# A change to a kernel

A Trainium2 kernel in raw Bass. Each change is traced through the code before it is run; then its result is given, and at the end why.

## The inputs

From the reference program:

~~~python
D_MODEL = 1024
BATCH = 1
SEQ = 256
DEPTH = 2
CHUNK = 64
EPS = 1e-6
N_A = DEPTH // 2
N_B = DEPTH - N_A
A_CHUNK = 128
A_DFF = 2 * D_MODEL
A_GROUPS = 8
A_GROUP_DIM = A_DFF // A_GROUPS
B_HEADS = 16
B_HEAD_DIM = D_MODEL // B_HEADS
N_LEFT_CHUNKS = 8
BAND = (N_LEFT_CHUNKS + 1) * CHUNK
MAX_REL = 256
ATTN_SCALE = B_HEAD_DIM ** -0.5
NEG_INF = -1e30
FFN_HIDDEN = -(-8 * D_MODEL // (3 * 256)) * 256
CONV_CH = D_MODEL // 4
CONV_WIDTH = 31
MOBA_HEADS = 4
MOBA_HEAD_DIM = D_MODEL // 16
MOBA_WIDTH = MOBA_HEADS * MOBA_HEAD_DIM
MOBA_BLOCK = 256
MOBA_TOPK = 3
MOBA_Q_CHUNK = 64
GLA_HEADS = 4
GLA_WIDTH = D_MODEL // 2
GLA_DV = GLA_WIDTH // GLA_HEADS
GLA_DK = GLA_DV // 2
GLA_GATE_RANK = 16
GLA_TAU = 16.0
GLA_CHUNK = 32
MIX_WIDTH = CONV_CH + MOBA_WIDTH + GLA_WIDTH
D_FF = 2816
FFN_CONV_WIDTH = 3
NORM_EPS = 1e-6
NEG_INF_2 = -1e30
COL_A = 2 * CONV_CH
COL_B = 3 * MOBA_WIDTH
COL_C_Q = GLA_HEADS * GLA_DK
COL_C_K = GLA_HEADS * GLA_DK
COL_C_V = GLA_WIDTH
def setup_inputs(seed=0):
    out = dict(first_inputs(seed))
    for name, value in second_inputs(seed + 1).items():
        if name != "x":
            out[name + "_2"] = value
    return out
def setup_inputs(seed=0):
    import zlib
    import numpy as np
    out = dict(_drawn_inputs(seed))
    spreads = {}
    factors = {'a_sgu_norm': 4.077,
     'kv_norm': 6.094,
     'b_norm': 8.0,
     'b_rel_bias': 3.802,
     'conv_b_2': 2.864,
     'conv_ln_b_2': 6.536,
     'ffn_conv_b_2': 3.083}
    for name, (base, spread) in spreads.items():
        noise = np.random.default_rng([zlib.crc32(name.encode()), seed]).standard_normal(out[name].shape)
        drawn = base * np.exp(spread * noise) if base else spread * noise
        out[name] = __import__('jax').numpy.asarray(drawn.astype(out[name].dtype))
    for name, factor in factors.items():
        out[name] = (out[name] * factor).astype(out[name].dtype)
    return out
~~~

## The kernel

This version passes the check below. Parts that the changes do not touch are left out, as marked.

~~~python
from contextlib import ExitStack
import numpy as np
import concourse.bass as bass
from concourse import mybir
P = 128
F32 = mybir.dt.float32
F32R = mybir.dt.float32r
U32 = mybir.dt.uint32
ALU = mybir.AluOpType
ACT = mybir.ActivationFunctionType
AX = mybir.AxisListType
D = 1024
SEQ = 256
M = SEQ // P
# ... lines 15 to 20 left out
HEADS, DH = 16, 64
# ... lines 22 to 24 left out
CONV_CH, TAPS = 256, 31
GH, DK, DV = 4, 64, 128
GCH = 32
NCH = SEQ // GCH
# ... lines 29 to 44 left out
POOL_TAPS = 20
# ... lines 46 to 51 left out
def two_blocks_kernel(nc, x_in, stream, cols, bs_col, ws_t, gs_row, fin_row, fin2_row, rel_rows, ffn_cw,
                      conv_w, conv_ln, moba_g, gla_g, gate_w, gate_b, gate_in, out):
    ctx = ExitStack()
    with ctx:
# ... lines 56 to 94 left out
        cln = const("cln", [2, 2, 2])
        mog = const("mog", [2, 2])
        glg = const("glg", [2, 4])
        stat = const("stat", [320])
        bnst = const("bnst", [2, 8])
        mvv = const("mvv", [2, 2])
# ... lines 101 to 123 left out
        cacc = at("cacc", [2, SEQ], o_sc + 576)
# ... lines 125 to 131 left out
        rs = at("rs", [M, 512], o_sc + 4160)
# ... lines 133 to 139 left out
        ycs = at("ycs", [2, SEQ], o_sc + 8256)
# ... lines 141 to 153 left out
        cvn = at("cvn", [M, 256], o_sb + 1152)
        og = at("og", [M, 512], o_sb + 1664)
# ... lines 156 to 158 left out
        cacc2 = at("cacc2", [SEQ], o_sb + 3200)
        acc = [ctx.enter_context(nc.psum_tensor(f"acc{i}", [P, 512], F32)) for i in range(4)]
        tb = [ctx.enter_context(nc.psum_tensor(f"tb{i}", [P, 512], F32)) for i in range(4)]
# ... lines 162 to 176 left out
        t_s, t_sb, t_mx, t_p, t_rd, t_pt, t_ptc, t_o, t_on = (
# ... lines 178 to 185 left out
        x_ltr, x_bn, x_ag, x_lms, x_lr, x_nrm, x_btr, x_sl = (
            sem("conv_ln_" + n) for n in ("transposed", "stats", "mean", "var", "rstd", "normed", "back", "silu"))
        x_ev = sem("mix_kept")
# ... lines 189 to 194 left out
        x_at0, x_A, x_Am, x_dS, x_St, x_o, x_oc = (
            sem("gla_" + n) for n in ("masked_zeroed", "scores", "scores_masked", "state_inc", "state", "o", "o_kept"))
        x_osq, x_oss, x_oms, x_or, x_on, x_ytr, x_yg, x_yh, x_yl = (
            sem("head_" + n) for n in ("squared", "summed", "meaned", "rms", "normed", "y_transposed", "y_gained",
                                       "y_hi", "y_lo"))
        x_on2 = sem("head_gated")
        x_mtr, x_mcp = sem("moba_transposed"), sem("moba_kept")
        x_pm, x_pa, x_tap1 = sem("conv_pool_product"), sem("conv_pool_sum"), sem("conv_tap_second")
# ... lines 203 to 211 left out
        STATS = {0: 0, 1: 1, 2: 2, 3: 3, 4: 5, 5: 6, 6: 7, 7: 8}
# ... lines 213 to 260 left out
        def _(pool):
# ... lines 262 to 277 left out
            def root(r):
                pool.wait_ge(n_sq, 2 * r + 2)
                pool.tensor_scalar(ssq(r, 0, 2), ssq(r, 0, 2), 1.0 / D, EPS, ALU.mult, ALU.add).then_inc(n_ms, 1)
                pool.wait_ge(n_ms, r + 1)
                pool.tensor_tensor(stat[:, 2 * r:2 * r + 2], ssq(r, 0, 2), mhalf[:, 0:2], ALU.pow).then_inc(n_r, 1)
# ... lines 283 to 289 left out
            pool.tensor_scalar(stat[:, 66:68], stat[:, 64:66], 1.0 / DFF_A, EPS, ALU.mult, ALU.add).then_inc(a_ms, 1)
            pool.wait_ge(a_ms, 1)
            pool.tensor_tensor(stat[:, 68:70], stat[:, 66:68], mhalf[:, 0:2], ALU.pow).then_inc(a_r, 1)
            root(1)
            root(2)
            for c in range(HEADS // 2):
# ... lines 296 to 298 left out
                if c >= 2:
                    pool.wait_ge(t_sb, 2 * (c - 2) + 2)
# ... lines 301 to 305 left out
            pool.dma_start(frow[:, :], fin_row.to_broadcast([P, D])).then_inc(f_row, 16)
            root(FIN1)
            root(5)
            def head_root(l, i, w):
                pool.wait_ge(x_oss, 2 * l + i + 1)
                pool.tensor_scalar(stat[:, 80 + 8 * i:88 + 8 * i], stat[:, 96 + 8 * i:104 + 8 * i], 1.0 / w, EPS,
                                   ALU.mult, ALU.add).then_inc(x_oms, 1)
                pool.wait_ge(x_oms, 2 * l + i + 1)
                pool.tensor_tensor(stat[:, 112 + 8 * i:120 + 8 * i], stat[:, 80 + 8 * i:88 + 8 * i], mhalf[:, 0:8],
                                   ALU.pow).then_inc(x_or, 1)
            for l in range(2):
# ... lines 317 to 320 left out
                pool.memset(hpad[:, :, 0:TAPS - 1], 0.0).then_inc(x_pad, 1)
# ... lines 322 to 325 left out
                for i in range(POOL_TAPS):
                    dst = ptap if i else cacc2
                    if i > 1:
                        pool.wait_ge(x_pa, (POOL_TAPS - 1) * l + i - 1)
                    pool.tensor_scalar(dst[:, :], hpad[:, 1, i:i + SEQ], cw[:, l, 1, i:i + 1], None,
                                       ALU.mult).then_inc(x_pm, 1)
# ... lines 332 to 342 stand in the diff
                    pool.wait_ge(f_lo, 2 * CTF)
                    pool.dma_start(frow[:, :], fin2_row.to_broadcast([P, D])).then_inc(f_row, 16)
                root(7 + 2 * l)
        @block.scalar
        def _(act):
            act.dma_start(gcol[:, :, :], cols).then_inc(gains_loaded, 16)
            act.dma_start(ws_sb[:, :, :], ws_t).then_inc(consts_loaded, 16)
            act.dma_start(gs_sb[:, :], gs_row.to_broadcast([P, DFF_A])).then_inc(consts_loaded, 16)
# ... lines 351 to 353 left out
            act.dma_start(cln[:, :, :, :], conv_ln).then_inc(consts_loaded, 16)
            act.dma_start(mog[:, :, :], moba_g).then_inc(consts_loaded, 16)
            act.dma_start(glg[:, :, :], gla_g).then_inc(consts_loaded, 16)
            def hi(U, t=0):
                if U >= TOTAL:
                    return
                s = U % SLOTS
                act.wait_ge(raw_ready[s], 16 * (U // SLOTS + 1) + 16 * t)
                if U >= SLOTS:
                    act.wait_ge(unit_used, U - SLOTS + 1 + 4 * t)
                act.activation(whi[:, s, :], raw[:, s, :], ACT.Copy).then_inc(hi_ready, 1)
            def norm_hi(k, q):
                m, c = divmod(q, 2)
                act.wait_ge(n_gm, 4 * k + q + 1)
                act.activation(xth[:, 4 * c:4 * c + 4, m * P:(m + 1) * P],
                               (xg0 if k == 0 else xg)[:, q, :].rearrange("p (k t) -> p k t", t=P),
                               ACT.Copy).then_inc(n_hi, 1)
# ... lines 371 to 389 left out
            def gmlp_act(j):
                for m in range(M):
# ... lines 392 to 400 left out
                    act.activation(o, pair_bank(j + PAIR_IN, m)[:, :], ACT.Gelu, scale=rms(0, m)).then_inc(a_ev, 1)
                if j < 4:
                    for m in range(M):
# ... lines 404 to 406 left out
                        act.activation(junk0[:, 0:512], v_a[:, m, 512 * j:512 * j + 512], ACT.Square,
                                       accum_out=stat[:, 128 + 4 * m + j:129 + 4 * m + j]).then_inc(a_vsq, 1)
            def spatial_keep(m):
                for b in range(4):
                    act.wait_ge(a_sp, 4 * m + b + 1)
                    act.activation(v_a[:, m, 512 * b:512 * b + 512], tb[b][:, :], ACT.Copy).then_inc(a_spc, 1)
# ... lines 413 to 440 left out
            def glu(e, U0, C0, k, pair):
                def silu(j, t=0):
                    for m in range(M):
# ... lines 444 to 446 left out
                        act.activation(sg[:, j % 2, m, :], pair_bank(j + pair, m)[:, 0:256], ACT.Silu,
                                       scale=rms(STATS[k], m)).then_inc(g_silu, 1)
                def keep(j, t=0):
                    act.wait_ge(g_tr, CTF * e + j + 1 + 2 * t)
                    act.activation(yth[:, bass.ds((2 * j + 4 * t) * SEQ, 512)], tb[j % 2][:, :], ACT.Copy).then_inc(g_hi, 1)
# ... lines 452 to 476 left out
            def kvq_keep(j):
                for m in range(M):
# ... lines 479 to 489 left out
                    act.activation(o, pair_bank(j + PAIR_KVQ, m)[:, :], ACT.Copy, scale=rms(STATS[2], m)).then_inc(k_ev, 1)
# ... lines 491 to 497 left out
            def heads(h0, n, sb, pt, s0, banks):
                def keep(i):
                    h = h0 + i
                    act.wait_ge(t_pt, h + 1)
                    if i >= 2:
                        act.wait_ge(t_o, h - 1)
                    act.activation(pt[:, i % 2, :], banks[i % 2][:, 0:384], ACT.Copy).then_inc(t_ptc, 1)
                def exp(i):
                    h = h0 + i
                    for m in range(M):
                        act.wait_ge(t_mx, 2 * h + m + 1)
                        w = sb[:, i % 2, 0:P] if m == 0 else sb[:, i % 2, P:3 * P]
                        act.activation(w, w, ACT.Exp, bias=stat[:, s0 + 2 * i + m:s0 + 2 * i + m + 1],
                                       accum_out=stat[:, s0 + 2 * n + 2 * i + m:s0 + 2 * n + 2 * i + m + 1]
                                       ).then_inc(t_p, 1)
                return exp, keep
            h_exp, h_keep = heads(0, HEADS, sb1, pt1, 136, acc[2:4])
            for i in range(HEADS):
                h_exp(i)
                if i:
                    h_keep(i - 1)
            h_keep(HEADS - 1)
            for b in range(4):
                act.wait_ge(w_tr, b + 1)
                m, c = b % 2, b // 2
                act.activation(yth3[:, 8 + 4 * c:12 + 4 * c, m * P:(m + 1) * P],
                               tb[b][:, :].rearrange("p (k t) -> p k t", t=P), ACT.Copy).then_inc(w_hi, 1)
# ... lines 525 to 533 left out
            for l in range(2):
# ... lines 535 to 540 left out
                act.activation(ginh[:, :], gin[:, :], ACT.Copy).then_inc(x_gh, 1)
                hi(U0 + 3)
                act.wait_ge(n_r, r + 1)
                for m in range(M):
                    wait_group(act, C0, U0 + 2, m)
                    act.activation(sgc[:, m, :], pair_bank(pair, m)[:, 256:512], ACT.Sigmoid,
                                   scale=rms(r, m)).then_inc(x_sig, 1)
                act.wait_ge(x_g16, l + 1)
                for m in range(M):
                    act.activation(g16[:, m, :], tb[0][:, RANK * m:RANK * m + RANK], ACT.Copy,
                                   scale=rms(r, m)).then_inc(x_g16c, 1)
                hi(U0 + 4)
                act.wait_ge(x_gT, l + 1)
                act.activation(gT[0:RANK, :], tb[2][0:RANK, 0:SEQ], ACT.Copy).then_inc(x_gTc, 1)
                act.wait_ge(x_ctr, l + 1)
                act.wait_ge(x_pad, l + 1)
                act.activation(hpad[:, :, TAPS - 1:TAPS - 1 + SEQ], tb[1][:, :].rearrange("p (a t) -> p a t", t=SEQ),
                               ACT.Copy).then_inc(x_cpad, 1)
                hi(U0 + 5)
                act.wait_ge(x_lg, l + 1)
                tm = tmp[:, :, :].rearrange("p m c -> p (m c)")
                act.activation(tm, tb[3][:, :], ACT.Abs).then_inc(x_ab, 1)
                act.wait_ge(x_ab, l + 1)
# ... lines 564 to 571 stand in the diff
                act.wait_ge(n_lo, 4 * k + 4)
                keep(1, gqk)
                hi(U0 + 6)
                act.wait_ge(x_cs, l + 1)
                act.wait_ge(n_sq, 2 * r + 2)
                flat = [z[:, :, :].rearrange("p a t -> p (a t)") for z in (gG, eG, nG, dG)]
                act.activation(flat[0], tb[3][:, :], ACT.Copy).then_inc(x_G, 1)
                act.activation(flat[1], tb[3][:, :], ACT.Exp, scale=1.0 / TAU).then_inc(x_e1, 1)
                act.activation(flat[2], tb[3][:, :], ACT.Exp, scale=-1.0 / TAU).then_inc(x_e1, 1)
                hi(U0 + 7)
                act.wait_ge(x_gd, l + 1)
                act.activation(flat[3], flat[3], ACT.Exp, scale=1.0 / TAU).then_inc(x_e2, 1)
                keep(2, gv)
                hi(U0 + 8)
                act.wait_ge(x_kdtr, l + 1)
                act.activation(kdt[:, :, :].rearrange("p m c -> p (m c)"), tb[0][:, :], ACT.Copy).then_inc(x_kdc, 1)
                hi(U0 + 9)
                keep(3, mqk)
                hi(U0 + 10)
                act.wait_ge(x_mtr, 2 * l + 1)
                act.activation(mqT[:, :, :].rearrange("p a t -> p (a t)"), tb[1][:, :], ACT.Copy).then_inc(x_mcp, 1)
                act.wait_ge(x_mtr, 2 * l + 2)
                act.activation(mkT[:, :, :].rearrange("p a t -> p (a t)"), tb[2][:, :], ACT.Copy).then_inc(x_mcp, 1)
                keep(4, mv, 256)
# ... lines 596 to 626 stand in the diff
                act.activation(yth[:, 512:1024], xg[:, 0, :], ACT.Copy).then_inc(x_yh, 1)
                hi(U0 + 15)
                hi(U0 + 16)
                norm(k + 1)
                U1, C1, r1 = U0 + 15, C0 + 6, STATS[k + 1]
                def up_keep(j, t=0):
                    for m in range(M):
# ... lines 634 to 636 left out
                        act.activation(us[:, j % 2, m, :], pair_bank(j + pair, m)[:, :], ACT.Copy,
                                       scale=rms(r1, m)).then_inc(f_ev, 1)
                def tap2(j, t=0):
# ... lines 640 to 642 left out
                    for a in range(4):
                        c = 16 * j + 4 * a
                        o = act.activation(cv[:, j % 2, a, :], tb[2 * (j % 2) + a // 2][:, (a % 2) * SEQ:(a % 2 + 1) * SEQ],
                                           ACT.Identity, scale=fcw[:, l, bass.ds(c + 2 + 32 * t, 1)],
                                           bias=fcw[:, l, bass.ds(c + 3 + 32 * t, 1)])
                    o.then_inc(f_t0, 1)
                def fsilu(j, t=0):
                    act.wait_ge(f_t2, CTF * l + j + 1 + 2 * t)
                    act.activation(cv[:, j % 2, 0:2, :], cv[:, j % 2, 0:2, :], ACT.Silu).then_inc(f_si, 1)
                def fhi(j, t=0):
                    act.wait_ge(f_pr, CTF * l + j + 1 + 2 * t)
                    act.activation(yth[:, bass.ds((2 * j + 4 * t) * SEQ, 512)],
                                   pr[:, j % 2, :, :].rearrange("p a t -> p (a t)"), ACT.Copy).then_inc(f_hi, 1)
# ... lines 656 to 684 left out
        def _(dve):
            def lo(U, t=0):
# ... lines 687 to 690 left out
                dve.tensor_tensor(wlo[:, s, :], raw[:, s, :], whi[:, s, :], ALU.subtract).then_inc(lo_ready, 1)
            def add(k, q):
# ... lines 693 to 695 left out
                dve.tensor_tensor(xs, out_bank(OUT_PAIR[k], m, c)[:, :], xs, ALU.add).then_inc(n_add, 1)
# ... lines 697 to 776 left out
            def glu(e, U0, k, pair):
# ... lines 778 to 782 left out
                def keep(j, t=0):
                    dve.wait_ge(g_hi, CTF * e + j + 1 + 2 * t)
                    s = bass.ds((2 * j + 4 * t) * SEQ, 512)
                    dve.tensor_tensor(ytl[:, s], tb[j % 2][:, :], yth[:, s], ALU.subtract).then_inc(g_lo, 1)
# ... lines 787 to 818 left out
            def kq_copy(i):
                dst, c = (kT, i) if i < 2 else (qT, i - 2)
# ... lines 821 to 832 left out
            def heads(h0, n, sb, s0, bias, dst, s_banks, o_banks):
                scale = float(DH) ** -0.5
                def finish(i):
                    h = h0 + i
                    dve.wait_ge(t_p, 2 * h + 2)
                    rd = stat[:, s0 + 4 * n + 2 * i:s0 + 4 * n + 2 * i + 2]
                    dve.reciprocal(rd, stat[:, s0 + 2 * n + 2 * i:s0 + 2 * n + 2 * i + 2]).then_inc(t_rd, 1)
                    dve.wait_ge(t_rd, h + 1)
                    dve.wait_ge(t_o, h + 1)
                    dve.tensor_tensor(dst(i), o_banks[i % 2].rearrange("p (m d) -> p m d", d=DH),
                                      rd.unsqueeze(2).to_broadcast([P, M, DH]), ALU.mult).then_inc(t_on, 1)
                def begin(i):
                    h = h0 + i
                    dve.wait_ge(t_s, h + 1)
                    if i >= 2:
                        dve.wait_ge(t_pt, h - 1)
                    b = bias(i)
                    dve.scalar_tensor_tensor(sb[:, i % 2, 0:P], s_banks[i % 2][:, 0:P], scale, b[:, P:2 * P],
                                             ALU.mult, ALU.add)
                    dve.scalar_tensor_tensor(sb[:, i % 2, P:3 * P], s_banks[i % 2][:, P:3 * P], scale, b,
                                             ALU.mult, ALU.add).then_inc(t_sb, 1)
                    dve.wait_ge(t_sb, h + 1)
                    for m, w in enumerate((sb[:, i % 2, 0:P], sb[:, i % 2, P:3 * P])):
                        dve.tensor_reduce(stat[:, s0 + 2 * i + m:s0 + 2 * i + m + 1], w, AX.X, ALU.max,
                                          negate=True).then_inc(t_mx, 1)
                return begin, finish
# ... lines 859 to 862 left out
            begin, finish = heads(0, HEADS, sb1, 136, rel,
# ... lines 864 to 870 left out
            for b in range(4):
# ... lines 872 to 874 left out
                dve.tensor_tensor(ytl3[:, s[0], s[1]], tb[b][:, :].rearrange("p (k t) -> p k t", t=P),
                                  yth3[:, s[0], s[1]], ALU.subtract).then_inc(w_lo, 1)
# ... lines 877 to 880 left out
            def apply(r, e):
                dve.wait_ge(n_r, r + 1)
                dve.wait_ge(f_row, 16 * (e + 1))
                for m in range(M):
                    dve.scalar_tensor_tensor(x[:, m, :], x[:, m, :], rms(r, m), frow[:, :], ALU.mult,
                                             ALU.mult).then_inc(f_app, 1)
            for q in range(4):
                add(4, q)
            apply(FIN1, 0)
            norm(4)
            for l in range(2):
# ... lines 892 to 897 left out
                dve.tensor_tensor(ginl[:, :], gin[:, :], ginh[:, :], ALU.subtract).then_inc(x_gl, 1)
                lo(U0 + 3)
                for m in range(M):
                    dve.wait_ge(x_sig, 2 * l + m + 1)
                    dve.scalar_tensor_tensor(hc[:, m, :], pair_bank(pair, m)[:, 0:256], rms(r, m), sgc[:, m, :],
                                             ALU.mult, ALU.mult).then_inc(x_gated, 1)
                lo(U0 + 4)
                lo(U0 + 5)
                first = [(0, i) for i in range(TAPS)]
                second = [(1, i) for i in range(POOL_TAPS, TAPS)]
# ... lines 908 to 910 left out
                def taps(n0, n1):
                    for a, i in order[n0:n1]:
                        src = hpad[:, a, i:i + SEQ]
                        w = cw[:, l, a, i:i + 1]
                        i0, done, n = (0, x_tap, TAPS) if a == 0 else (POOL_TAPS, x_tap1, TAPS - POOL_TAPS + 1)
                        if i == i0:
                            dve.tensor_scalar(cacc[:, a, :], src, w, cw[:, l, a, TAPS:TAPS + 1], ALU.mult,
                                              ALU.add).then_inc(done, 1)
                        else:
                            dve.wait_ge(done, n * l + i - i0)
# ... lines 921 to 932 stand in the diff
                d4 = dG[:, :, :].rearrange("p a (n c) -> p (a n) c", c=GCH)
                dve.tensor_tensor(d4, g4[:, :, GCH - 1:GCH].to_broadcast([P, 2 * NCH, GCH]), g4,
                                  ALU.subtract).then_inc(x_gd, 1)
                dve.wait_ge(x_e1, 2 * l + 2)
                e4 = eG[:, :, :].rearrange("p a (n c) -> p a n c", c=GCH)
                dve.tensor_copy(dec[:, :, :], e4[:, :, :, GCH - 1]).then_inc(x_qg, 1)
                dve.wait_ge(x_qktr, 2 * l + 2)
                dve.wait_ge(x_qg, 3 * l + 1)
# ... lines 941 to 950 stand in the diff
                    dve.wait_ge(x_A, 2 * l + b + 1)
# ... lines 952 to 958 stand in the diff
                    if n:
                        dve.wait_ge(x_St, (NCH - 1) * l + n)
                    for a in range(2):
                        inc = tb[3 * (n % 2)][:, P * a:P * a + P]
                        if n == 0:
                            o = dve.tensor_copy(st_g[:, 0, a, :], inc)
                        else:
                            o = dve.scalar_tensor_tensor(st_g[:, n, a, :], st_g[:, n - 1, a, :], dec[:, a, n:n + 1],
# ... lines 967 to 1034 stand in the diff
                mof = mo[:, :, :].rearrange("p m c -> p (m c)")
                dve.wait_ge(t_on, HEADS + 4 * l + 4)
                dve.wait_ge(x_yg, 3 * l + 2)
                dve.tensor_tensor(msq[:, :, :].rearrange("p m c -> p (m c)"), mof, mof, ALU.mult).then_inc(x_osq, 1)
                dve.wait_ge(x_osq, 2 * l + 2)
                dve.tensor_reduce(stat[:, 104:112], msq[:, :, :].rearrange("p m (h d) -> p (m h) d", d=DH), AX.X,
                                  ALU.add).then_inc(x_oss, 1)
                lo(U0 + 14)
                dve.wait_ge(x_or, 2 * l + 2)
                m3 = mo[:, :, :].rearrange("p m (h d) -> p (m h) d", d=DH)
                dve.tensor_tensor(m3, m3, stat[:, 120:128].unsqueeze(2).to_broadcast([P, 8, DH]),
                                  ALU.mult).then_inc(x_on, 1)
                dve.wait_ge(x_ytr, 3 * l + 3)
                dve.tensor_tensor(xg[:, 0, :].rearrange("p (a t) -> p a t", t=SEQ),
                                  tb[0][:, :].rearrange("p (a t) -> p a t", t=SEQ),
                                  mog[:, l, :].unsqueeze(2).to_broadcast([P, 2, SEQ]), ALU.mult).then_inc(x_yg, 1)
                dve.wait_ge(x_yh, 4 * l + 4)
                dve.tensor_tensor(ytl[:, 512:1024], xg[:, 0, :], yth[:, 512:1024], ALU.subtract).then_inc(x_yl, 1)
# ... lines 1053 to 1056 left out
                def taps10(j, t=0):
                    dve.wait_ge(f_t0, CTF * l + j + 1 + 2 * t)
                    for tap, s in ((1, f_t1), (0, f_t2)):
                        back = 2 - tap
                        for a in range(4):
                            src = tb[2 * (j % 2) + a // 2][:, (a % 2) * SEQ:(a % 2 + 1) * SEQ - back]
                            dst = cv[:, j % 2, a, back:SEQ]
                            o = dve.scalar_tensor_tensor(dst, src, fcw[:, l, bass.ds(16 * j + 4 * a + tap + 32 * t, 1)],
                                                         dst, ALU.mult, ALU.add)
# ... lines 1066 to 1068 left out
                def product(j, t=0):
                    dve.wait_ge(f_si, CTF * l + j + 1 + 2 * t)
                    dve.tensor_tensor(pr[:, j % 2, :, :], cv[:, j % 2, 0:2, :], cv[:, j % 2, 2:4, :],
                                      ALU.mult).then_inc(f_pr, 1)
                def flo(j, t=0):
                    dve.wait_ge(f_hi, CTF * l + j + 1 + 2 * t)
                    s = bass.ds((2 * j + 4 * t) * SEQ, 512)
                    dve.tensor_tensor(ytl[:, s], pr[:, j % 2, :, :].rearrange("p a t -> p (a t)"), yth[:, s],
                                      ALU.subtract).then_inc(f_lo, 1)
# ... lines 1078 to 1105 left out
        def _(pe):
# ... lines 1107 to 1129 left out
            def turn(o, i, n=P):
                return pe.transpose(o, i, ident[0:n, 0:n])
# ... lines 1132 to 1213 left out
            def glu(e, U0, k, pair):
                def glu_turn(j, t=0):
# ... lines 1216 to 1218 left out
                    for m in range(M):
                        for i in range(2):
                            mm = turn(tb[j % 2][:, i * SEQ + m * P:i * SEQ + (m + 1) * P],
# ... lines 1222 to 1246 left out
            def kvq_turn(i):
                j = i if i < 2 else i + 2
                for m in range(M):
# ... lines 1250 to 1254 left out
                    for n in range(4):
                        mm = turn(tb[2 * (i % 2) + m][:, n * P:(n + 1) * P], st[:, m, n * P:(n + 1) * P])
                    mm.then_inc(k_tr, 1)
            for j in range(6):
                for m in range(M):
                    if j >= 2:
                        pe.wait_ge(k_ev, 2 * (j - 2) + m + 1)
                    a, b = (xth, xtl) if j < 4 else (yth3, ytl3)
                    in_group(pair_bank(j + PAIR_KVQ, m)[:, :], m, U_KVQ + 2 * j, a=a, b=b,
                             norm=n_lo if j == 0 else q_lo if j == 4 else None, count=8 if j == 0 else 0,
                             mid=last_turn(2) if j == 0 and m == 0 else None)
# ... lines 1266 to 1276 stand in the diff
                              stop=True).then_inc(t_s, 1)
                def p_turn(i):
                    h = h0 + i
                    pe.wait_ge(t_p, 2 * h + 2)
                    if i >= 2 or (i and p_banks[0] is p_banks[1]):
                        pe.wait_ge(t_ptc, h if p_banks[0] is p_banks[1] else h - 1)
                    for n3 in range(3):
                        mm = turn(p_banks[i % 2][:, n3 * P:(n3 + 1) * P], sb[:, i % 2, n3 * P:(n3 + 1) * P])
                    mm.then_inc(t_pt, 1)
                def pv(i):
                    h = h0 + i
                    pe.wait_ge(t_ptc, h + 1)
                    if i >= 2:
                        pe.wait_ge(t_on, h - 1)
                    o = o_banks[i % 2]
                    pe.matmul(o[:, 0:DH], pt[:, i % 2, 0:P], v(0, i), start=True, stop=True)
                    pe.matmul(o[:, DH:2 * DH], pt[:, i % 2, P:2 * P], v(0, i), start=True, stop=False)
                    pe.matmul(o[:, DH:2 * DH], pt[:, i % 2, 2 * P:3 * P], v(1, i), start=False,
                              stop=True).then_inc(t_o, 1)
                return scores, p_turn, pv
            pe.wait_ge(k_cp, 8)
            pe.wait_ge(k_ev, 12)
            scores, p_turn, pv = heads(0, HEADS, qT, kT, sb1, pt1, lambda m, i: vt[:, m, DH * i:DH * i + DH],
# ... lines 1300 to 1309 left out
            pe.wait_ge(t_on, HEADS)
            for b in range(4):
                m, c = b % 2, b // 2
                for i in range(4):
                    mm = turn(tb[b][:, i * P:(i + 1) * P], qTo[:, 4 * c + i, m, :])
# ... lines 1315 to 1325 left out
            for l in range(2):
                U0, k = gu(l), 4 + 2 * l
                pair = pair_mix(l)
                def step(j, m0={}, m1={}, end=None):
                    for m in range(M):
                        if j >= 2:
                            if j == 2:
                                pe.wait_ge(x_gated, 2 * l + m + 1)
                            else:
                                pe.wait_ge(x_ev, 10 * l + 2 * (j - 3) + m + 1)
# ... lines 1336 to 1382 left out
                def kd_turn():
                    pe.wait_ge(x_kd, l + 1)
                    for m in range(M):
                        for a in range(2):
                            mm = turn(tb[0][:, m * 256 + a * P:m * 256 + (a + 1) * P], dG[:, a, m * P:(m + 1) * P])
# ... lines 1388 to 1396 left out
                def state_inc(n):
                    m, p = n // 4, slice(GCH * (n % 4), GCH * (n % 4) + GCH)
                    if n == 0:
                        pe.wait_ge(x_kdc, l + 1)
                        pe.wait_ge(x_ev, 10 * l + 4)
                    if n >= 2:
                        pe.wait_ge(x_St, (NCH - 1) * l + n - 1)
                    for a in range(2):
                        for b in range(2):
                            h = 2 * a + b
                            mm = pe.matmul(tb[3 * (n % 2)][DK * b:DK * b + DK, P * a:P * a + P],
                                           kdt[p, m, h * DK:(h + 1) * DK], gv[p, m, h * DV:(h + 1) * DV],
                                           start=True, stop=True)
                    mm.then_inc(x_dS, 1)
                def mqk_turn():
                    pe.wait_ge(x_ev, 10 * l + 6)
                    pe.wait_ge(x_Am, 2 * l + 2)
                    for z in range(2):
                        for a in range(2):
                            for m in range(M):
                                mm = turn(tb[1 + z][:, a * SEQ + m * P:a * SEQ + (m + 1) * P],
                                          mqk[:, m, 256 * z + a * P:256 * z + (a + 1) * P])
                        mm.then_inc(x_mtr, 1)
                def gla_out(b):
                    if b == 0:
                        pe.wait_ge(x_St, (NCH - 1) * (l + 1))
                    else:
                        pe.wait_ge(x_oc, 2 * l + 1)
                    p = slice(DK * b, DK * b + DK)
                    for m in range(M):
                        for a in range(2):
                            h, c0 = 2 * a + b, (2 * m + a) * P
                            mm = pe.matmul(tb[0][:, c0:c0 + P], aT[:, b, c0:c0 + P], gv[:, m, h * DV:(h + 1) * DV],
                                           start=True, stop=False, skip_group_check=True)
                            for c in range(4):
                                n = 4 * m + c
                                if n == 0:
                                    continue
                                mm = pe.matmul(tb[0][GCH * c:GCH * (c + 1), c0:c0 + P],
                                               eG[p, a, n * GCH:(n + 1) * GCH], st_g[p, n - 1, a, :], start=False,
# ... lines 1437 to 1473 stand in the diff
                            f(*a)
                    return run
                step(1, m0={3: gate_turn}, end=conv_turn, m1={3: logits})
                step(2, end=cumsum, m1={3: qk_turn})
                step(3, m0={5: kd_turn}, end=all_of((gla_scores, (0,)), (gla_scores, (1,))),
                     m1={5: lambda: state_inc(0)})
# ... lines 1480 to 1482 left out
                for m in range(M):
                    pe.wait_ge(x_ev, 10 * l + 2 + m + 1)
# ... lines 1485 to 1492 left out
                        mqk_turn()
                        state_inc(3)
                state_inc(4)
                def first_scores():
# ... lines 1497 to 1522 stand in the diff
                    if j >= 2:
                        pe.wait_ge(f_t2, CTF * l + j - 1 + 2 * t)
                    for a in range(4):
                        for m in range(M):
                            mm = turn(tb[2 * (j % 2) + a // 2][:, (a % 2) * SEQ + m * P:(a % 2) * SEQ + (m + 1) * P],
# ... lines 1528 to 1566 left out
def kernel(x, a_norm, a_w_in, a_sgu_norm, a_w_spatial, a_b_spatial, a_w_out, kv_norm, w_kv, b_norm, b_w_q,
# ... lines 1568 to 1589 left out
    taps = np.concatenate([fw, fb[:, None, :]], axis=1)
    taps = taps.reshape(2, 4, 2, CTF, 2, P).transpose(5, 0, 3, 2, 4, 1).reshape(P, 2, CTF * 16)
# ... lines 1592 to 1621 left out
~~~

## The check

Each version is built for the chip and then run in the instruction-level simulator with its race detector on. The run must end, and the outputs must be finite and agree with the reference within bounds. A version can fail by a data race, a semaphore race, a deadlock, NaN or inf, wrong values, a read of memory that it has not written, or a refusal by the build. The simulator fills memory that was never written with NaN and refuses most reads of bytes that still belong to an earlier tile. The race detector takes semaphore waits and drains, with what follows from them, as order. Queue order serves between TensorE's matmuls and transposes, except in the row-tile case below; on another engine it does not order a compute instruction's write after an earlier compute instruction's read, whatever the distance. It also counts as data races, when nothing orders them, two engines on one PSUM bank and 32-partition quadrant, reads included; two matmuls from different row tiles of one tiling mode into one bank and quadrant; and two Pool instructions in which different Q7 cores both read or both write the same 16 partitions, the cores being counted from each operand's start partition. A wait on an engine's compute instruction covers its earlier compute instructions. Most reads of SBUF or PSUM bytes last written under another tensor's name are refused, padding included.

## Change 1, to the kernel above

~~~diff
--- before.py
+++ after.py
@@ -332,11 +332,11 @@
                     pool.wait_ge(x_pm, POOL_TAPS * l + i + 1)
                     if i:
                         pool.tensor_tensor(cacc2[:, :], cacc2[:, :], ptap[:, :], ALU.add).then_inc(x_pa, 1)
-                head_root(l, 0, DV)
                 pool.wait_ge(x_ag, 2 * l + 2)
                 pool.tensor_scalar(stat[:, 72:74], mvv[:, :, 1], 1.0, LN_EPS, ALU.mult, ALU.add).then_inc(x_lms, 1)
                 pool.wait_ge(x_lms, l + 1)
                 pool.tensor_tensor(stat[:, 74:76], stat[:, 72:74], mhalf[:, 0:2], ALU.pow).then_inc(x_lr, 1)
+                head_root(l, 0, DV)
                 head_root(l, 1, DH)
                 root(6 + 2 * l)
                 if l == 1:
@@ -564,8 +564,8 @@
                 act.activation(tm, tm, ACT.Exp, scale=-1.0).then_inc(x_ex, 1)
                 act.wait_ge(x_ex, l + 1)
                 act.activation(tm, tm, ACT.Ln, bias=ones[:, 0:1]).then_inc(x_ln, 1)
-                def keep(j, dst, n=512, func=ACT.Copy):
-                    for m in range(M):
+                def keep(j, dst, n=512, func=ACT.Copy, tiles=range(M)):
+                    for m in tiles:
                         wait_group(act, C0 + j, U0 + MIX_END[j], m)
                         act.activation(dst[:, m, :], pair_bank(j + pair, m)[:, 0:n], func,
                                        scale=rms(r, m)).then_inc(x_ev, 1)
@@ -596,31 +596,32 @@
                 hi(U0 + 11)
                 h_exp, h_keep = heads(HEADS + 4 * l, 4, sb2, pt2, 232 + 24 * l, [tb[1], tb[1]])
                 h_exp(0)
-                h_exp(1)
-                hi(U0 + 12)
-                h_keep(0)
                 def o_keep(b):
                     act.wait_ge(x_o, 2 * l + b + 1)
                     act.activation(og[:, :, :].rearrange("p m (a b d) -> p b (m a) d", b=2, d=DV)[:, b, :, :],
                                    tb[0][:, :].rearrange("p (c d) -> p c d", d=DV), ACT.Copy).then_inc(x_oc, 1)
                 o_keep(0)
-                o_keep(1)
-                keep(5, rs, 512, ACT.Silu)
+                h_keep(0)
                 act.wait_ge(x_btr, l + 1)
                 for a in range(2):
-                    act.activation(ycs[:, a, :], tb[0][:, a * SEQ:(a + 1) * SEQ], ACT.Silu, scale=cln[:, l, a, 0:1],
+                    act.activation(ycs[:, a, :], tb[3][:, a * SEQ:(a + 1) * SEQ], ACT.Silu, scale=cln[:, l, a, 0:1],
                                    bias=cln[:, l, a, 1:2]).then_inc(x_sl, 1)
+                o_keep(1)
                 act.wait_ge(x_sl, 2 * l + 2)
                 act.activation(yth[:, 0:512], ycs[:, :, :].rearrange("p a t -> p (a t)"), ACT.Copy).then_inc(x_yh, 1)
+                keep(5, rs, 512, ACT.Silu, (0,))
+                hi(U0 + 12)
+                h_exp(1)
                 h_keep(1)
+                keep(5, rs, 512, ACT.Silu, (1,))
+                h_exp(2)
                 for m in range(M):
                     act.wait_ge(x_yg, 3 * l + 1 + m)
                     act.activation(yth3[:, 4:8, m * P:(m + 1) * P], xg[:, 1 + m, :].rearrange("p (k t) -> p k t", t=P),
                                    ACT.Copy).then_inc(x_yh, 1)
-                h_exp(2)
+                h_keep(2)
                 h_exp(3)
                 hi(U0 + 13)
-                h_keep(2)
                 h_keep(3)
                 hi(U0 + 14)
                 act.wait_ge(x_yg, 3 * l + 3)
@@ -921,12 +922,12 @@
                             dve.scalar_tensor_tensor(cacc[:, a, :], src, w, cacc[:, a, :], ALU.mult,
                                                      ALU.add).then_inc(done, 1)
                 dve.wait_ge(x_cpad, l + 1)
-                taps(0, 4)
+                taps(0, 9)
                 dve.wait_ge(x_ln, l + 1)
                 dve.scalar_tensor_tensor(la[:, :, :].rearrange("p m c -> p (m c)"), tb[3][:, :], 0.0,
                                          tmp[:, :, :].rearrange("p m c -> p (m c)"), ALU.min,
                                          ALU.subtract).then_inc(x_la, 1)
-                taps(4, 8)
+                taps(9, 14)
                 lo(U0 + 6)
                 dve.wait_ge(x_G, l + 1)
                 g4 = gG[:, :, :].rearrange("p a (n c) -> p (a n) c", c=GCH)
@@ -941,10 +942,11 @@
                 ef, nf, df = (z[:, :, :].rearrange("p a t -> p (a t)") for z in (eG, nG, dG))
                 dve.scalar_tensor_tensor(ef, tb[1][:, :], float(DK) ** -0.5, ef, ALU.mult, ALU.mult).then_inc(x_qg, 1)
                 dve.tensor_tensor(nf, tb[2][:, :], nf, ALU.mult).then_inc(x_qg, 1)
+                taps(14, 17)
                 lo(U0 + 7)
                 dve.wait_ge(x_e2, l + 1)
                 dve.tensor_tensor(df, tb[2][:, :], df, ALU.mult).then_inc(x_kd, 1)
-                taps(8, 12)
+                taps(17, 24)
                 lo(U0 + 8)
                 dve.wait_ge(x_at0, l + 1)
                 for b in range(2):
@@ -952,7 +954,7 @@
                     for c in range(0, 4 * P, P):
                         o = dve.copy_predicated(aT[:, b, c:c + P], tri[:, :].bitcast(U32), tb[1 + b][:, c:c + P])
                     o.then_inc(x_Am, 1)
-                taps(12, 15)
+                taps(24, 28)
                 lo(U0 + 9)
                 def state(n):
                     dve.wait_ge(x_dS, (NCH - 1) * l + n + 1)
@@ -967,68 +969,67 @@
                                                          inc, ALU.mult, ALU.add)
                     o.then_inc(x_St, 1)
                 state(0)
-                taps(15, 18)
+                taps(28, 31)
                 state(1)
                 state(2)
-                taps(18, 20)
+                taps(31, 34)
                 state(3)
                 lo(U0 + 10)
                 state(4)
-                taps(20, 24)
+                taps(34, 38)
                 state(5)
-                taps(24, 28)
+                taps(38, 42)
+                dve.wait_ge(x_pa, (POOL_TAPS - 1) * (l + 1))
+                dve.wait_ge(x_tap1, (TAPS - POOL_TAPS + 1) * l + TAPS - POOL_TAPS)
+                dve.tensor_tensor(cacc[:, 1, :], cacc[:, 1, :], cacc2[:, :], ALU.add).then_inc(x_tap1, 1)
+                state(6)
                 lo(U0 + 11)
-                state(6)
                 moc = mo[:, :, :].rearrange("p m (h d) -> p m h d", d=DH)
                 begin, finish = heads(HEADS + 4 * l, 4, sb2, 232 + 24 * l, lambda i: cmask[:, :],
                                       lambda i: moc[:, :, i, :], tb[2:4], [tb[2][:, 384:512], tb[3][:, 384:512]])
                 begin(0)
-                taps(28, 32)
-                begin(1)
+                for m in range(M):
+                    dve.wait_ge(x_ltr, l + 1)
+                    dve.bn_stats(bnst[:, m, 0:6], tb[3][:, m * 256:(m + 1) * 256]).then_inc(x_bn, 1)
+                    dve.wait_ge(x_bn, 2 * l + m + 1)
+                    dve.bn_aggr(mvv[:, m, :], bnst[:, m, 0:6]).then_inc(x_ag, 1)
+                dve.wait_ge(x_lr, l + 1)
+                for m in range(M):
+                    dve.tensor_scalar(cvn[:, m, :], tb[3][:, m * 256:(m + 1) * 256], mvv[:, m, 0:1],
+                                      stat[:, 74 + m:75 + m], ALU.subtract, ALU.mult).then_inc(x_nrm, 1)
                 lo(U0 + 12)
-                taps(32, 42)
-                dve.wait_ge(x_pa, (POOL_TAPS - 1) * (l + 1))
-                dve.wait_ge(x_tap1, (TAPS - POOL_TAPS + 1) * l + TAPS - POOL_TAPS)
-                dve.tensor_tensor(cacc[:, 1, :], cacc[:, 1, :], cacc2[:, :], ALU.add).then_inc(x_tap1, 1)
                 ogf = og[:, :, :].rearrange("p m c -> p (m c)")
                 dve.wait_ge(x_oc, 2 * l + 2)
                 dve.tensor_tensor(osq[:, :, :].rearrange("p m c -> p (m c)"), ogf, ogf, ALU.mult).then_inc(x_osq, 1)
                 dve.wait_ge(x_osq, 2 * l + 1)
                 dve.tensor_reduce(stat[:, 96:104], osq[:, :, :].rearrange("p m (h d) -> p (m h) d", d=DV), AX.X,
                                   ALU.add).then_inc(x_oss, 1)
-                for m in range(M):
-                    dve.wait_ge(x_ltr, l + 1)
-                    dve.bn_stats(bnst[:, m, 0:6], tb[0][:, m * 256:(m + 1) * 256]).then_inc(x_bn, 1)
-                    dve.wait_ge(x_bn, 2 * l + m + 1)
-                    dve.bn_aggr(mvv[:, m, :], bnst[:, m, 0:6]).then_inc(x_ag, 1)
-                dve.wait_ge(x_or, 2 * l + 1)
-                o3 = og[:, :, :].rearrange("p m (h d) -> p (m h) d", d=DV)
-                dve.tensor_tensor(o3, o3, stat[:, 112:120].unsqueeze(2).to_broadcast([P, 8, DV]),
-                                  ALU.mult).then_inc(x_on, 1)
-                dve.wait_ge(x_lr, l + 1)
-                for m in range(M):
-                    dve.tensor_scalar(cvn[:, m, :], tb[0][:, m * 256:(m + 1) * 256], mvv[:, m, 0:1],
-                                      stat[:, 74 + m:75 + m], ALU.subtract, ALU.mult).then_inc(x_nrm, 1)
-                dve.wait_ge(x_on, 2 * l + 1)
-                dve.wait_ge(x_ev, 10 * l + 10)
-                dve.tensor_tensor(ogf, ogf, rs[:, :, :].rearrange("p m c -> p (m c)"), ALU.mult).then_inc(x_on2, 1)
                 dve.wait_ge(x_yh, 4 * l + 1)
                 dve.tensor_tensor(ytl[:, 0:512], ycs[:, :, :].rearrange("p a t -> p (a t)"), yth[:, 0:512],
                                   ALU.subtract).then_inc(x_yl, 1)
+                begin(1)
+                finish(0)
+                begin(2)
+                dve.wait_ge(x_or, 2 * l + 1)
+                for m in range(M):
+                    dve.wait_ge(x_ev, 10 * l + 9 + m)
+                    for h in range(GH):
+                        o = og[:, m, h * DV:(h + 1) * DV]
+                        mm = dve.scalar_tensor_tensor(o, o, stat[:, 112 + GH * m + h:113 + GH * m + h],
+                                                      rs[:, m, h * DV:(h + 1) * DV], ALU.mult, ALU.mult)
+                    mm.then_inc(x_on2, 1)
+                finish(1)
                 for m in range(M):
                     dve.wait_ge(x_ytr, 3 * l + 1 + m)
                     dve.tensor_tensor(xg[:, 1 + m, :].rearrange("p (k t) -> p k t", t=P),
                                       tb[0][:, :].rearrange("p (k t) -> p k t", t=P),
                                       glg[:, l, :].unsqueeze(2).to_broadcast([P, 4, P]), ALU.mult).then_inc(x_yg, 1)
-                begin(2)
                 for m in range(M):
                     s = slice(4, 8), slice(m * P, (m + 1) * P)
                     dve.wait_ge(x_yh, 4 * l + 2 + m)
                     dve.tensor_tensor(ytl3[:, s[0], s[1]], xg[:, 1 + m, :].rearrange("p (k t) -> p k t", t=P),
                                       yth3[:, s[0], s[1]], ALU.subtract).then_inc(x_yl, 1)
-                finish(0)
                 begin(3)
-                finish(1)
                 lo(U0 + 13)
                 finish(2)
                 finish(3)
@@ -1266,11 +1267,11 @@
                     if m == 0 and j in (1, 2, 5):
                         kvq_turn(j - 1 if j < 3 else 2)
             kvq_turn(3)
-            def heads(h0, n, q, kk, sb, pt, v, s_banks, p_banks, o_banks):
+            def heads(h0, n, q, kk, sb, pt, v, s_banks, p_banks, o_banks, shared=False):
                 def scores(i):
                     h = h0 + i
                     if i >= 2:
-                        pe.wait_ge(t_sb, h - 1)
+                        pe.wait_ge(t_on if shared else t_sb, h - 1)
                     p, c = slice(DH * (i % 2), DH * (i % 2) + DH), i // 2
                     pe.matmul(s_banks[i % 2][:, 0:P], q[p, c, 0:P], kk[p, c, 0:P], start=True, stop=True)
                     pe.matmul(s_banks[i % 2][:, P:3 * P], q[p, c, P:2 * P], kk[p, c, :], start=True,
@@ -1437,37 +1438,35 @@
                                                stop=True, skip_group_check=True)
                     mm.then_inc(x_o, 1)
                 def ln_turn():
-                    pe.wait_ge(x_oc, 2 * l + 2)
+                    pe.wait_ge(x_St, (NCH - 1) * l + 6)
                     pe.wait_ge(x_tap, TAPS * (l + 1))
                     pe.wait_ge(x_tap1, (TAPS - POOL_TAPS + 1) * (l + 1))
                     for m in range(M):
                         for a in range(2):
-                            mm = turn(tb[0][:, m * 256 + a * P:m * 256 + (a + 1) * P], cacc[:, a, m * P:(m + 1) * P])
+                            mm = turn(tb[3][:, m * 256 + a * P:m * 256 + (a + 1) * P], cacc[:, a, m * P:(m + 1) * P])
                     mm.then_inc(x_ltr, 1)
                 def ln_back():
                     pe.wait_ge(x_nrm, 2 * l + 2)
                     for a in range(2):
                         for m in range(M):
-                            mm = turn(tb[0][:, a * SEQ + m * P:a * SEQ + (m + 1) * P], cvn[:, m, a * P:(a + 1) * P])
+                            mm = turn(tb[3][:, a * SEQ + m * P:a * SEQ + (m + 1) * P], cvn[:, m, a * P:(a + 1) * P])
                     mm.then_inc(x_btr, 1)
                 def y_turn(m):
-                    if m == 0:
-                        pe.wait_ge(x_sl, 2 * l + 2)
-                        pe.wait_ge(x_on2, l + 1)
-                    else:
+                    pe.wait_ge(x_on2, 2 * l + m + 1)
+                    if m:
                         pe.wait_ge(x_yg, 3 * l + 1)
                     for i in range(4):
                         mm = turn(tb[0][:, i * P:(i + 1) * P], og[:, m, i * P:(i + 1) * P])
                     mm.then_inc(x_ytr, 1)
                 def mo_turn():
-                    pe.wait_ge(x_on, 2 * l + 2)
+                    pe.wait_ge(x_on, l + 1)
                     pe.wait_ge(x_yg, 3 * l + 2)
                     for a in range(2):
                         for m in range(M):
                             mm = turn(tb[0][:, a * SEQ + m * P:a * SEQ + (m + 1) * P], mo[:, m, a * P:(a + 1) * P])
                     mm.then_inc(x_ytr, 1)
                 h_s, h_t, h_v = heads(HEADS + 4 * l, 4, mqT, mkT, sb2, pt2, lambda m, i: mv[:, m, DH * i:DH * i + DH],
-                                      tb[2:4], [tb[1], tb[1]], [tb[2][:, 384:512], tb[3][:, 384:512]])
+                                      tb[2:4], [tb[1], tb[1]], [tb[2][:, 384:512], tb[3][:, 384:512]], shared=True)
                 def all_of(*parts):
                     def run():
                         for f, a in parts:
@@ -1497,26 +1496,27 @@
                     pe.wait_ge(x_mcp, 2 * l + 2)
                     h_s(0)
                 def second_scores():
-                    pe.wait_ge(x_St, (NCH - 1) * l + 6)
+                    pe.wait_ge(x_sl, 2 * l + 2)
                     h_s(1)
                 def first_pv():
                     pe.wait_ge(x_ev, 10 * l + 8)
                     h_v(0)
                 step(5, m0={1: lambda: state_inc(5), 3: all_of((state_inc, (6,)), (first_scores, ())),
-                            5: second_scores},
-                     end=all_of((gla_out, (0,)), (h_t, (0,))),
-                     m1={1: lambda: gla_out(1), 5: all_of((first_pv, ()), (ln_turn, ()))})
+                            5: all_of((ln_turn, ()), (gla_out, (0,)))},
+                     end=lambda: h_t(0),
+                     m1={1: all_of((gla_out, (1,)), (ln_back, ())), 5: all_of((first_pv, ()), (second_scores, ()))})
                 h_t(1)
-                ln_back()
+                h_s(2)
                 def mix_ready(j):
                     if isinstance(j, tuple):
                         pe.wait_ge(x_ev, 10 * l + (8 if j[1] == 0 else 10))
                     else:
-                        pe.wait_ge(x_yl, 4 * l + (1, 3, 3, 4)[j])
+                        pe.wait_ge(x_yl, 4 * l + (1, 2, 3, 4)[j])
                 out_product(k + 1, U0 + 11, 4, pair, 0, mix_ready, order=MIX_ORDER, hooks={
-                    (0, 0): lambda: h_s(2), (0, 1): all_of((y_turn, (0,)), (h_v, (1,))),
-                    (0, 3): all_of((y_turn, (1,)), (h_s, (3,)), (h_t, (2,))),
-                    (1, 1): lambda: h_v(2), (1, 2): lambda: h_t(3), (2, 1): lambda: h_v(3), (2, 3): mo_turn})
+                    (0, 0): lambda: h_v(1), (0, 1): lambda: y_turn(0), (0, 2): all_of((h_s, (3,)), (y_turn, (1,))),
+                    (0, 3): lambda: h_t(2), (1, 0): lambda: h_v(2),
+                    (1, 1): all_of((h_t, (3,)), (pe.wait_ge, (x_yl, 4 * l + 3))), (1, 2): lambda: h_v(3),
+                    (2, 1): mo_turn})
                 U1 = U0 + 15
                 def ffn_turn(j, t=0):
                     pe.wait_ge(f_ev, 2 * CTF * l + 2 * j + 2 + 4 * t)
~~~

### Trace

1. Hunks in order.
- Pool: `head_root(l,0,DV)` moves after the LN root (`x_lms`, `x_lr`).
- ACT `keep` gains `tiles`.
- ACT mix order changes; the conv Silu reads `tb[3]`; `keep(5)` splits per m.
- DVE `taps` ranges move earlier (total 42 = 31 + 11).
- DVE: the `cacc2` add moves before `state(6)`; `bn_stats`/`cvn` read `tb[3]`; the `og` scaling becomes per-head `scalar_tensor_tensor`, `x_on2` twice per layer, `x_on` once; `begin`/`finish` reordered.
- PE `scores` waits `t_on` when `shared`.
- PE `ln_turn`/`ln_back` write `tb[3]`; `y_turn`, `mo_turn` waits change.
- PE hooks reordered; `mix_ready` counts (1,2,3,4).

2. New orders for l=0, H=16.
PE: state_inc5, state_inc6, h_s0, ln_turn, gla_out0, h_t0, gla_out1, ln_back, h_v0, h_s1 (end of step 5), h_t1, h_s2, h_v1, y_turn0, h_s3, y_turn1, h_t2, h_v2, h_t3, wait `x_yl`>=3, h_v3, mo_turn.
ACT: hi11, exp0, o_keep0, h_keep0, Silu, o_keep1, yth[0:512], keep5(0), hi12, exp1, h_keep1, keep5(1), exp2, two yth3 copies, h_keep2, exp3, hi13, h_keep3, hi14, last yth.
DVE: add, state6, lo11, begin0, bn, cvn, lo12, osq, reduce, ytl[0:512], begin1, finish0, begin2, og, finish1, two xg, two ytl3, begin3, lo13, finish2, finish3.

3. Does a cycle form among the head waits? h_s2 waits `t_on`>=17, finish0. finish0 follows begin1, which waits `t_s`>=18 (h_s1, earlier on PE), and needs `t_o`>=17 (h_v0, earlier). begin1 follows the `x_yh`>=1 wait; ACT yth[0:512] needs Silu (`x_btr`, ln_back), and o_keep1 (`x_o`>=2, gla_out1), both before h_s1. ln_back needs `x_nrm`>=2: cvn needs `x_ltr`, `x_lr`; Pool LN root now precedes head_root, so only `x_ag` is needed. h_s3 waits `t_on`>=18, finish1, after og: needs `x_or`>=1, `x_ev`>=9,10. keep5(1) follows h_keep1 (`t_pt`>=18, h_t1, which needs exp1 after begin1). All precede on PE. finish1 needs h_v1, before h_s3. y_turn0 needs `x_on2`>=1, after begin2, which waits `t_s`>=19 (h_s2) and `t_pt`>=17. y_turn1 waits `x_yg`>=1: xg0 follows finish1 and needs `x_ytr`>=1. h_t2 needs exp2 only. h_v2: `t_ptc`>=19, h_keep2 follows both yth3 copies, needing `x_yg`>=2, y_turn1: earlier. h_t3 needs exp3 after begin3 (`t_s`>=20, `t_pt`>=18). Each wait resolves backward.

4. Weight stream: lo12 on DVE needs hi12 (its waits are left out; `hi_ready` presumably). hi12 on ACT now follows o_keep1, yth[0:512] and keep5(0); keep5(0) needs group m=0 of step 5 done, which PE finishes before h_t0. Nothing before hi12 needs DVE work after lo12: Silu needs cvn, before lo12. hi12 waits `unit_used`>=U0+12-SLOTS+1; SLOTS is left out. In the passing code hi12 came before h_keep0, so earlier still relative to PE; that unit is used no later than before. lo11 now follows state6 and the add: state6 needs state_inc6, at m0 index 3 of step 5. Unit U0+11 is the first of `out_product`, after step 5, so step 5 does not need it. lo13 follows begin3 and the ytl3 pair; the hooks at (0,x) belong to the first unit; which unit (1,x) uses is set in `out_product`, left out. hi13 follows exp3 in both versions and h_t3 at (1,1) needs exp3 only; unit 13 first serves j=2, after h_v3 at (1,2), and hi13 needs nothing beyond. No cycle printed.

5. `tb[3]` users. state_inc(n) odd writes `tb[3]`; last is n=5, read by state5, `x_St`=6. ln_turn waits `x_St`>=6: closed. Earlier ACT reads of `tb[3]` (`x_G`, `x_e1`) are covered through DVE's `x_e1` wait before state5. bn and cvn read after `x_ltr`; ln_back waits `x_nrm`>=2, covering bn too. Silu reads after `x_btr`; DVE reads ended via `x_nrm`→`x_btr`. h_s1 waits `x_sl`>=2. begin1 reads; h_v1 writes `[384:512]` after `t_ptc`>=18 ← h_t1 ← exp1 ← `t_mx` after begin1. finish1 reads; h_s3 waits `t_on`>=18. begin3 → exp3 → h_t3 → h_keep3 → h_v3. Row tiles: state_inc5 (rows 32, K=32) to ln_turn is semaphore-ordered via state5; ln_back to h_s1 via `x_sl`. Chain complete.

6. `tb[2]`. h_s0 after `x_mcp`>=2. begin0 → exp0 → h_t0 → h_keep0 → h_v0. finish0 → h_s2 by `t_on`>=17; begin0 earlier on DVE is covered. h_v2 waits `t_on`>=17 and `t_ptc`>=19 chain after begin2. Ordered.

7. `tb[0]`. state_inc6 → state6 (`x_St`=7) → gla_out0 → o_keep0 → gla_out1 (`x_oc`>=1) → o_keep1. y_turn0 waits `x_on2`>=1, after DVE's `x_oc`>=2 wait: covered. y_turn1 and mo_turn wait `x_yg`. `tb[1]`: h_t0 needs `t_p`>=34, ACT after the `mqT` copy; h_t1 waits `t_ptc`>=17, h_t2 >=18, h_t3 >=19.

8. Counts. `x_ev` per layer: keep 1..4 give 8, keep5 gives 9,10; og waits 9+m. `x_on` once per layer: mo_turn waits l+1, the m3 multiply. `x_on2` 2l+m+1 matches. `x_yh`: 1, 2, 3, 4 in the same order; `x_yl` the same. `x_tap1`: n=12; eleven taps then the add waits 11, ln_turn waits 12. If `order` interleaves, the waits inside `taps` stay the same. `mix_ready`: j=1 waits 2 (m=0 half of ytl3), and hook (1,1) waits 3 before later work; whether the m=1 matmuls fall after that hook depends on `out_product`, left out.

9. og in place: osq reads `og`, then og writes on DVE. `x_or`>=1 follows `x_oss`, after the reduce, after `x_osq`: ordered. `stat[112+4m+h]` spans 112..119, layout (m h) matches the reduce. `rs` head layout matches `og` elementwise as before. Operands all SBUF, partition 0. `mm.then_inc` on the last covers earlier ones. y_turn0 reads `og[:,0]` while DVE writes `og[:,1]`: disjoint.

10. Aliased SBUF with earlier timing. `cvn` (o_sb+1152..1664) is now written right after begin0, before o_keep; `ycs` earlier too. Whatever else occupies these bytes is left out. If `cvn` overlays `eG`, `st_g` or `aT`, gla_out would still read them: cvn is not ordered after gla_out0/1 by printed waits (needs `x_ltr`, before gla_out0). `og` adjacent is written after gla_out only partially; the layout cannot be formed. `ycs` Silu follows `x_btr`, after gla_out1 on PE. `osq`/`sb2`/`msq` are also unprinted. Taps read `hpad` and `cw` and update `cacc`, already begun at taps(0,..).

11. Same-engine hazards. begin2 writes `sb[0]`, read by h_t0 (`t_pt`>=17) and exp0 before it. begin3 waits `t_pt`>=18. h_keep2 waits `t_o`>=17. xg[1+m] writes: earlier norm readers covered long before. `stat[96:104]` layer 1 rewrite follows `x_or` of layer 0. Pool `stat[72:74]` rewrite waits `x_ag`, whose DVE chain follows `x_lr`. `mvv` rewrite in layer 1 follows `x_lr`>=1 for Pool's read, and `x_nrm`→`x_btr`→`x_yh` for DVE's own cvn reads. Semaphore race: `x_on`, `x_on2` have single incrementing engines.

12. No printed line gives a certain fault. Remaining risks lie in the unprinted overlay of `cvn` and in `out_product`'s hook placement for `x_yl`>=3. The riskiest printed new access is ln_turn writing `tb[3]` and h_s1 reusing it, closed by `pe.wait_ge(x_St, (NCH - 1) * l + 6)` and `pe.wait_ge(x_sl, 2 * l + 2)`. The forecast is a pass, with a data race the likeliest alternative.

Verdict before the run: it passes the check (chance of passing: 62 in 100).

### Result

The version passed the check.

## Why change 1 passed

A near version failed with a data race:

~~~text
PsumBankConflict: PSUM bank conflict (core 0): PE WRITE(tb2) and the earlier DVE READ(tb2) both use PSUM bank 6, partitions 0-31, and nothing orders them: the earlier instruction is DVE instruction #479 and engine PE is only synchronized with DVE instructions through #477.
Prior Instruction I-3063 : DVE TensorTensor wait:S[attn_pv]>=17 out=[dt.float32@mo_127_set:[[512, 128], [256, 2], [1, 64]]] in=[dt.float32@tb2_set+384:[[512, 128], [1, 128]], dt.float32@stat_69_set+248:[[320, 128], [1, 2], [0, 64]]] op=AluOpType.mult  update:S[attn_normed]++1
[cut]
~~~

From that version to this one:

~~~diff
--- before.py
+++ after.py
@@ -1268,9 +1268,9 @@
                         kvq_turn(j - 1 if j < 3 else 2)
             kvq_turn(3)
-            def heads(h0, n, q, kk, sb, pt, v, s_banks, p_banks, o_banks):
+            def heads(h0, n, q, kk, sb, pt, v, s_banks, p_banks, o_banks, shared=False):
                 def scores(i):
                     h = h0 + i
                     if i >= 2:
-                        pe.wait_ge(t_sb, h - 1)
+                        pe.wait_ge(t_on if shared else t_sb, h - 1)
                     p, c = slice(DH * (i % 2), DH * (i % 2) + DH), i // 2
                     pe.matmul(s_banks[i % 2][:, 0:P], q[p, c, 0:P], kk[p, c, 0:P], start=True, stop=True)
@@ -1467,5 +1467,5 @@
                     mm.then_inc(x_ytr, 1)
                 h_s, h_t, h_v = heads(HEADS + 4 * l, 4, mqT, mkT, sb2, pt2, lambda m, i: mv[:, m, DH * i:DH * i + DH],
-                                      tb[2:4], [tb[1], tb[1]], [tb[2][:, 384:512], tb[3][:, 384:512]])
+                                      tb[2:4], [tb[1], tb[1]], [tb[2][:, 384:512], tb[3][:, 384:512]], shared=True)
                 def all_of(*parts):
                     def run():
@@ -1514,5 +1514,5 @@
                         pe.wait_ge(x_yl, 4 * l + (1, 2, 3, 4)[j])
                 out_product(k + 1, U0 + 11, 4, pair, 0, mix_ready, order=MIX_ORDER, hooks={
-                    (0, 0): all_of((h_v, (1,)), (h_s, (3,))), (0, 1): lambda: y_turn(0), (0, 2): lambda: y_turn(1),
+                    (0, 0): lambda: h_v(1), (0, 1): lambda: y_turn(0), (0, 2): all_of((h_s, (3,)), (y_turn, (1,))),
                     (0, 3): lambda: h_t(2), (1, 0): lambda: h_v(2),
                     (1, 1): all_of((h_t, (3,)), (pe.wait_ge, (x_yl, 4 * l + 3))), (1, 2): lambda: h_v(3),
~~~

The MoBA `heads` call gives one PSUM bank two uses. The score banks are `tb[2:4]`, columns 0 to 384, and the output banks are `tb[2][:, 384:512]` and `tb[3][:, 384:512]`. The rule comes from the check and from the Trainium skill page "PSUM — Partial Sum Buffer": two engines in one bank and quadrant collide even on disjoint columns.

Before the change, VectorE ran `finish(0)` after `begin(2)` and `finish(1)` after `begin(3)`. The `t_s` wait in `begin` therefore put each read after the next scores write, and a `t_sb` wait was enough. The change moves `finish(0)` ahead of `begin(2)` and `finish(1)` ahead of `begin(3)`, which removes that order.

`pe.wait_ge(t_on if shared else t_sb, h - 1)` with `shared=True` orders each pair the other way, the scores write after the read: `h_s(2)` waits `t_on` >= 17 (`finish(0)`), and `h_s(3)` waits 18 (`finish(1)`).

The near version waited on `t_sb` >= 17, which is only `begin(0)`. Its message names I-3063, which reads `tb2_set+384` and `stat` at 248 = 232 + 4·4, so it is `finish(0)` of layer 0. The PE write is not named. It is likely `h_s(2)`, since `h_v(2)` already waits `t_on` >= 17. A run on the chip: not run.

The trace in hindsight. Step 6 decided it: "finish0 → h_s2 by `t_on`>=17", with step 5 closing `h_s(3)` at 18. Step 12 ranked `tb[3]` riskiest, while the near version broke on `tb[2]`.

False steps:
- Step 3, "h_t2 needs exp2 only": `p_turn` also waits `t_ptc` >= 18, as step 7 has it.
- Step 4, "h_t3 at (1,1) needs exp3 only": it also waits `t_ptc` >= 19.

Both counts come earlier on ScalarE than the matching exp, so no cycle follows.

Two smaller slips had no effect. Step 4, "hi13 needs nothing beyond": the printed `hi` also waits on `raw_ready` and, for units from `SLOTS` on, `unit_used`. Step 10, "before o_keep": only `o_keep(1)` is ordered after the `cvn` writes (through `x_nrm`, `x_btr` and the Silu); no printed wait orders `o_keep(0)` against them.

Steps 4, 8 and 10 rested on left-out lines (`SLOTS`, `out_product`, the SBUF overlay); "unit 13 first serves j=2" was a guess. The pass settles the `cvn` overlay and `x_yl` doubts for the simulator's check.

To carry over. When a change reorders readers of a PSUM bank that holds two results in different columns, list every access per bank. Check that the next TensorE write waits on the last reader of either column range, or that the reader waits on that write.
